# A change to a kernel

A Trainium2 kernel in Tile for eight cores. Each change is traced through the code before it is run; then its result is given, and at the end why.

## The inputs

From the reference program:

~~~python
D_MODEL = 1024
BATCH = 1
SEQ = 1024
DEPTH = 1
HEAD_DIM = 64
N_HEADS_A = 8
N_KV_A = 2
GQA_GROUP = N_HEADS_A // N_KV_A
N_HEADS_B = 8
WIDTH_A = N_HEADS_A * HEAD_DIM
WIDTH_B = N_HEADS_B * HEAD_DIM
KV_WIDTH_A = N_KV_A * HEAD_DIM
IN_WIDTH = WIDTH_A + 2 * KV_WIDTH_A + 3 * WIDTH_B
D_FF = 2816
CONV_WIDTH = 3
GRID_W = 64
ROPE_THETA = 10000.0
ROPE_AXIS_DIM = HEAD_DIM // 2
Q_BLOCK = 128
DIL_BLOCK = 64
DILATED_PATTERNS = ((128, 1), (512, 4), (2048, 16))
NORM_EPS = 1e-6
NEG_INF = -1e30
kernel_name = "hybrid_gqa_axialrope_dilated_alibi_convffn"
_drawn_inputs = setup_float32
def setup_float32(seed: int = 0) -> dict:
    key = jax.random.key(0)
    ks = jax.random.split(key, 16)
    f32 = jnp.float32
    def gain(k, n):
        return 1.0 + 0.05 * jax.random.normal(k, (n,), f32)
    return {
        "x": jax.random.normal(ks[0], (BATCH, SEQ, D_MODEL), f32),
        "norm1_g": gain(ks[1], D_MODEL),
        "w_in": jax.random.normal(ks[2], (D_MODEL, IN_WIDTH), f32) * D_MODEL ** -0.5,
        "qa_norm_g": gain(ks[3], HEAD_DIM),
        "ka_norm_g": gain(ks[4], HEAD_DIM),
        "qb_norm_g": gain(ks[5], HEAD_DIM),
        "kb_norm_g": gain(ks[6], HEAD_DIM),
        "outa_norm_g": gain(ks[7], WIDTH_A),
        "outb_norm_g": gain(ks[8], WIDTH_B),
        "w_out": jax.random.normal(ks[9], (WIDTH_A + WIDTH_B, D_MODEL), f32) * (WIDTH_A + WIDTH_B) ** -0.5,
        "norm2_g": gain(ks[10], D_MODEL),
        "w_up": jax.random.normal(ks[11], (D_MODEL, 2 * D_FF), f32) * D_MODEL ** -0.5,
        "conv_w": jax.random.normal(ks[12], (CONV_WIDTH, 2 * D_FF), f32) * CONV_WIDTH ** -0.5,
        "conv_b": 0.02 * jax.random.normal(ks[13], (2 * D_FF,), f32),
        "w_down": jax.random.normal(ks[14], (D_FF, D_MODEL), f32) * D_FF ** -0.5,
    }
def setup_float32(seed=0):
    import zlib
    import numpy as np
    out = dict(_drawn_inputs(seed))
    spreads = {}
    factors = {'conv_b': 4.717}
    for name, (base, spread) in spreads.items():
        noise = np.random.default_rng([zlib.crc32(name.encode()), seed]).standard_normal(out[name].shape)
        drawn = base * np.exp(spread * noise) if base else spread * noise
        out[name] = __import__('jax').numpy.asarray(drawn.astype(out[name].dtype))
    for name, factor in factors.items():
        out[name] = (out[name] * factor).astype(out[name].dtype)
    return out
def setup_inputs():
    return {k: jnp.asarray(v).astype(jnp.bfloat16) for k, v in setup_float32(0).items()}
~~~

## The kernel

This version passes the check below.

~~~python
import contextlib
import numpy as np
import concourse.bass as bass
from concourse import mybir
BF = mybir.dt.bfloat16
F32 = mybir.dt.float32
I32 = mybir.dt.int32
A = mybir.AluOpType
AF = mybir.ActivationFunctionType
AX = mybir.AxisListType
ET = mybir.EngineType
EPS = 1e-6
NEG = -1e30
LIMIT = 0x41A00000
GRP = [list(range(8))]
def input_shard_spec():
    return {}
def _bf16(a):
    return np.ascontiguousarray(a.astype(mybir.dt.np(BF)))
def _tables():
    rows = 1024 // 64
    row = np.repeat(np.arange(rows, dtype=np.float32), 64)
    col = np.tile(np.arange(64, dtype=np.float32), rows)
    inv = (np.float32(10000.0) ** (-np.arange(0, 32, 2, dtype=np.float32) / 32)).astype(np.float32)
    ar, ac = row[:, None] * inv[None], col[:, None] * inv[None]
    cr, sr, cc, sc = np.cos(ar), np.sin(ar), np.cos(ac), np.sin(ac)
    C = np.concatenate([cr, cr, cc, cc], 1)
    S = np.concatenate([-sr, sr, -sc, sc], 1)
    cs = np.stack([C, S], 1).reshape(8, 128, 2, 64).transpose(1, 2, 0, 3)
    p = np.arange(128)[:, None]
    b = np.zeros((8, 128, 640), np.float64)
    for h in range(8):
        slope = 2.0 ** (-(h + 1))
        d = np.arange(256)[None] - 64 - p
        b[h, :, :256] = np.where(np.abs(d) <= 64, -slope * np.abs(d), NEG)
        for i in range(3):
            d = np.arange(128)[None] + 128 * (1 - i) - p
            m = (np.abs(d) <= 64).astype(np.float64) + (d % 4 == 0)
            b[h, :, 256 + 128 * i : 384 + 128 * i] = np.where(
                m > 0, -slope * 4 * np.abs(d) + np.log(np.maximum(m, 1)), NEG
            )
    return _bf16(cs), _bf16(b), _bf16(np.exp(b)), _bf16(np.eye(128))
def kernel(tc, ins, outs):
    nc = tc.nc
    V, S, G, T = nc.vector, nc.scalar, nc.gpsimd, nc.tensor
    cs_np, bias_np, exp_np, id_np = _tables()
    d_cs = nc.inline_tensor(cs_np, name="rope_tab")
    d_bias = nc.inline_tensor(bias_np, name="bias_tab")
    d_exp = nc.inline_tensor(exp_np, name="expbias_tab")
    d_id = nc.inline_tensor(id_np, name="ident_tab")
    es = contextlib.ExitStack()
    def sbp(st, name, side="left", bufs=1):
        return st.enter_context(tc.sbuf_pool(name=name, bufs=bufs, side=side, reuse_waits="tile"))
    def psp(st, name, side="left", bufs=1):
        return st.enter_context(tc.psum_pool(name=name, bufs=bufs, side=side, reuse_waits="tile"))
    with es:
        cst = sbp(es, "cst")
        wts = sbp(es, "wts")
        ident = cst.tile([128, 128], BF, name="ident")
        vecT = cst.tile([128, 4, 44], F32, name="vecT")
        taps = cst.tile([128, 11, 4, 3, 33], BF, name="taps")
        gT = cst.tile([128, 3, 8], F32, name="gT")
        blk = cst.tile([128, 128], BF, name="blk")
        onesD = cst.tile([128, 128], BF, name="onesD")
        epsc = cst.tile([128, 1], F32, name="epsc")
        send = [cst.tile([128, 8, 66 + 2 * h], BF, name=f"send{h}") for h in range(2)]
        recv = [cst.tile([128, 8, 66 + 2 * h], BF, name=f"recv{h}") for h in range(2)]
        xown = [cst.tile([128, 8, 66 + 2 * h], BF, name=f"xown{h}") for h in range(2)]
        wout = wts.tile([128, 8, 1024], BF, name="wout")
        wup = [wts.tile([128, 8, 2, 256], BF, name=f"wup{i}") for i in range(11)]
        ea = contextlib.ExitStack()
        att = sbp(ea, "att", "right")
        pap = sbp(ea, "pap", "right", 5)
        eb = contextlib.ExitStack()
        p1 = sbp(eb, "p1")
        wk = sbp(eb, "wk", bufs=2)
        vec = att.tile([44, 4, 128], BF, name="vec")
        vg = att.tile([8, 3, 128], BF, name="vg")
        gq = p1.tile([128, 4, 64], BF, name="gq")
        gr = p1.tile([1, 4, 64], BF, name="gr")
        w_sb = p1.tile([128, 8, 6, 64], BF, name="w_sb")
        tab = p1.tile([128, 2, 8, 64], BF, name="tab")
        xT = p1.tile([128, 8, 1056], BF, name="xT")
        ropeC = p1.tile([128, 8, 2, 64], BF, name="ropeC")
        ropeS = p1.tile([128, 8, 2, 64], BF, name="ropeS")
        gsw = p1.tile([128, 2, 64], BF, name="gsw")
        ebt = att.tile([128, 640], BF, name="ebt")
        bias = att.tile([128, 640], BF, name="bias")
        def loadx(t):
            nc.sync.dma_start_transpose(
                out=xT[:, :, 16 + 128 * t : 144 + 128 * t], in_=ins["x"][0, 128 * t : 128 * t + 128, :]
            )
        S.preload_act_table_set("natural_log_exp_and_others")
        pida = nc.scalar.partition_id()
        loadx(0)
        G.dma_start(out=ident[:], in_=d_id[:])
        G.dma_start(out=vg[0:8, 0, :], in_=ins["norm1_g"].rearrange("(j p) -> j p", p=128))
        pid = nc.sync.partition_id()
        pidv = nc.vector.partition_id()
        wi = ins["w_in"]
        wqb = wi[:, 768:2304].rearrange("(k p) (i c) -> p k i c", p=128, i=3)
        wkv = wi[:, 512:768].rearrange("(k p) (i c) -> p k i c", p=128, i=2)
        wqa = wi[:, 0:512].rearrange("(k p) c -> p k c", p=128)
        pidg = nc.gpsimd.partition_id()
        for n in range(12):
            kk, i = n // 6, n % 6
            ks = slice(4 * kk, 4 * kk + 4)
            q, r = (nc.sync, pid) if n in (4, 5, 8, 9) else (G, pidg) if n in (6, 7) else (S, pida)
            if i == 0:
                src = wqa[:, ks, bass.ds(r * 64, 64)]
            elif i % 2:
                src = wqb[:, ks, i // 2, bass.ds(r * 64, 64)]
            else:
                src = wkv[:, ks, i // 2 - 1, bass.ds((r // 4) * 64, 64)]
            q.dma_start(out=w_sb[:, ks, i, :], in_=src)
        for n, g in enumerate(["qa_norm_g", "qb_norm_g", "ka_norm_g", "kb_norm_g"]):
            G.dma_start(out=gr[:, n, :], in_=ins[g][:].rearrange("(o d) -> o d", o=1))
        loadx(1)
        nc.sync.dma_start(out=tab[:], in_=d_cs[:])
        for t in range(2, 8):
            loadx(t)
        nc.sync.dma_start(out=ebt[:], in_=d_exp[bass.ds(pid, 1), :, :].rearrange("o p f -> (o p) f"))
        nc.sync.dma_start(out=bias[:], in_=d_bias[bass.ds(pid, 1), :, :].rearrange("o p f -> (o p) f"))
        wo = ins["w_out"].rearrange("(two r p) n -> two p r n", two=2, p=64)
        for r in range(8):
            for two in range(2):
                nc.sync.dma_start(out=wout[64 * two : 64 * two + 64, r, :], in_=wo[two, :, r, :])
        wu = ins["w_up"].rearrange("(k p) (g n) -> g p k n", p=128, g=2)
        for i in range(11):
            for g in range(2):
                for k in range(0, 8, 2):
                    nc.sync.dma_start(
                        out=wup[i][:, k : k + 2, g, :], in_=wu[g][:, k : k + 2, 256 * i : 256 * i + 256]
                    )
        ec = contextlib.ExitStack()
        with ea:
            qTA = att.tile([128, 1024], BF, name="qTA")
            kTA = att.tile([128, 1024], BF, name="kTA")
            qTB = att.tile([128, 1024], BF, name="qTB")
            kTB = att.tile([128, 1024], BF, name="kTB")
            vv = att.tile([128, 8, 4, 64], BF, name="vv")
            vB4 = att.tile([128, 8, 128], BF, name="vB4")
            cab = att.tile([128, 2], F32, name="cab")
            cmx = att.tile([128, 1], F32, name="cmx")
            can = att.tile([128, 2], F32, name="can")
            gmx = p1.tile([128, 4], F32, name="gmx")
            gB = p1.tile([128, 64], BF, name="gB")
            gBT = att.tile([128, 1], F32, name="gBT")
            man = lambda *e: tc.manual_schedule(engines=set(e))
            two = psp(es, "two", bufs=2)
            big = psp(ea, "big", "right", 2)
            po = psp(ea, "po", "right", 1)
            def bank():
                return two.tile([128, 512], F32, name="pt", tag="pt")
            def bankb():
                return two.tile([128, 8, 128], BF, name="ptb", tag="pt")
            def pair():
                return big.tile([128, 2, 512], F32, name="ps", tag="ps")
            def small(src, rows, n):
                ps = bankb()
                for s in range(n):
                    T.transpose(ps[:, s, 0:rows], src[0:rows, s, :], ident[0:rows, 0:rows])
                return ps[:, 0:n, 0:rows]
            def warm(n):
                ps = bank()
                for _ in range(n):
                    T.matmul(ps[:, 0:128], ident[:], ident[:], start=True, stop=True)
            kr = kTB[:].rearrange("d (m r) -> d r m", r=4)
            qr = qTB[:].rearrange("d (m r) -> d r m", r=4)
            WIN = [
                [(1, 0, 0), (2, 0, 256), (0, 1, 0), (3, 1, 192), (4, 1, 384)],
                [(5, 0, 0), (6, 0, 256), (7, 1, 0), (4, 1, 192), (3, 1, 384)],
            ]
            mx = att.tile([128, 32], F32, name="mx")
            nm = att.tile([1, 2, 1024], BF, name="nm")
            one = att.tile([1, 128], BF, name="one")
            mxb = att.tile([128, 24], BF, name="mxb")
            rc = att.tile([128, 512], F32, name="rc")
            rcb = rc[:].bitcast(BF).rearrange("p (a b) -> p a b", a=2)
            def span(h, t):
                lo, hi = max(128 * t - 64, 512 * h, 0), min(128 * t + 192, 512 * h + 512)
                return lo, hi, lo - 128 * t + 64
            class Attention:
                def __init__(self, h, slow, o=None):
                    self.h, self.slow, self.o, self.P = h, slow, o or [None, None], {}
                    self.nB = 0
                    self.steps = [("a", 0), ("a", 1), ("a", 2), ("b1", 0), ("b2", 0), ("a", 3)]
                    if h:
                        self.steps = [("b1", 0), ("b2", 0), ("a", 0), ("a", 1), ("a", 2), ("a", 3)]
                def scores(self, n, weigh=True, split=False):
                    kind, i = self.steps[n]
                    h, slow, q0 = self.h, self.slow, 512 * self.h
                    ps = None if split or slow else pair()
                    if slow:
                        return self.slow_scores(n)
                    P = pap.tile([128, 2, 512], BF, name="P", tag="P")
                    self.P[n] = P
                    f = lambda ap: ap.rearrange("p a b -> p (a b)")
                    if kind == "a":
                        for u in range(2):
                            t = 2 * i + u
                            o = bank() if split else ps[:, u, :]
                            T.matmul(o[:], kTA[:, 128 * t : 128 * t + 128], qTA[:, q0 : q0 + 512], start=True, stop=True)
                            if split:
                                S.activation(P[:, u, :], o[:], AF.Exp)
                        if not split:
                            S.activation(P[:], ps[:], AF.Exp)
                    elif kind == "b1":
                        for t, bk, off in WIN[h]:
                            lo, hi, e0 = span(h, t)
                            o = ps[:, bk, off : off + hi - lo]
                            T.matmul(o, kTB[:, 128 * t : 128 * t + 128], qTB[:, lo:hi], start=True, stop=True)
                        S.activation(f(P[:])[:, 0:960], f(ps[:])[:, 0:960], AF.Exp)
                    else:
                        for r in range(4):
                            for a in range(2):
                                o = ps[:, r // 2, 256 * (r % 2) + 128 * a : 256 * (r % 2) + 128 * a + 128]
                                T.matmul(
                                    o, kr[:, r, 128 * a : 128 * a + 128], qr[:, r, 128 * h : 128 * h + 128], start=True, stop=True
                                )
                        S.activation(P[:], ps[:], AF.Exp)
                    if weigh:
                        self.weigh(n)
                def slow_scores(self, n):
                    kind, i = self.steps[n]
                    h, q0 = self.h, 512 * self.h
                    P = self.P[n] = rcb
                    nmr = nm[:, 1].rearrange("o (m r) -> o r m", r=4)
                    def part(o, k, q, m, b=None):
                        T.matmul(o, k, q, start=True, stop=False)
                        if b is not None:
                            T.matmul(o, ident[:], b, start=False, stop=False)
                        T.matmul(o, one[0:1, 0:128], m, start=False, stop=True)
                    for u in range(2):
                        ps = bank()
                        if kind == "a":
                            t = 2 * i + u
                            part(ps[:], kTA[0:64, 128 * t : 128 * t + 128], qTA[0:64, q0 : q0 + 512], nm[:, 0, q0 : q0 + 512])
                            w = 512
                        elif kind == "b1":
                            w = 0
                            for t, bk, off in WIN[h]:
                                if bk == u:
                                    lo, hi, e0 = span(h, t)
                                    w = off + hi - lo
                                    part(
                                        ps[:, off:w], kTB[0:64, 128 * t : 128 * t + 128], qTB[0:64, lo:hi], nm[:, 1, lo:hi],
                                        bias[:, e0 : e0 + hi - lo],
                                    )
                        else:
                            e0 = 256 + 128 * (1 - h)
                            w = 512
                            for r in (2 * u, 2 * u + 1):
                                for a in range(2):
                                    c = 256 * (r % 2) + 128 * a
                                    part(
                                        ps[:, c : c + 128], kr[0:64, r, 128 * a : 128 * a + 128],
                                        qr[0:64, r, 128 * h : 128 * h + 128], nmr[:, r, 128 * h : 128 * h + 128],
                                        bias[:, e0 + 128 * a : e0 + 128 * a + 128],
                                    )
                        S.activation(P[:, u, 0:w], ps[:, 0:w], AF.Exp)
                def weigh(self, n):
                    kind, h = self.steps[n][0], self.h
                    if self.slow or kind == "a":
                        return
                    P = self.P[n]
                    if kind == "b1":
                        V.tensor_tensor(
                            P[:, 0].rearrange("p (a b) -> p a b", a=2),
                            P[:, 0].rearrange("p (a b) -> p a b", a=2),
                            ebt[:, 0:256].unsqueeze(1).to_broadcast([128, 2, 256]),
                            A.mult,
                        )
                        for t, bk, off in WIN[h][2:]:
                            lo, hi, e0 = span(h, t)
                            o = P[:, bk, off : off + hi - lo]
                            V.tensor_tensor(o, o, ebt[:, e0 : e0 + hi - lo], A.mult)
                    else:
                        e0 = 256 + 128 * (1 - h)
                        g = lambda ap: ap.rearrange("p b (r c) -> p (b r) c", r=2)
                        V.tensor_tensor(g(P[:]), g(P[:]), ebt[:, e0 : e0 + 256].unsqueeze(1).to_broadcast([128, 4, 256]), A.mult)
                def to_b(self, out, lhsT, rhs):
                    self.nB += 1
                    T.matmul(out, lhsT, rhs, start=(self.nB == 1), stop=(self.nB == 13), skip_group_check=True)
                def values(self, n):
                    kind, i = self.steps[n]
                    w = 0 if kind == "a" else 1
                    if self.o[w] is None:
                        self.o[w] = po.tile([128, 512], F32, name=f"o{w}", tag=f"o{w}")
                    oA, oB = self.o
                    h, q0, P = self.h, 512 * self.h, self.P.pop(n)
                    f = lambda ap: ap.rearrange("p a d -> p (a d)")
                    if kind == "a":
                        for u in range(2):
                            t = 2 * i + u
                            T.matmul(oA[:], f(vv[:, t, 0:2, :]), P[:, u, :], start=(t == 0), stop=(t == 7))
                    elif kind == "b1":
                        for t, bk, off in WIN[h]:
                            lo, hi, _e = span(h, t)
                            self.to_b(oB[:, lo - q0 : hi - q0], f(vv[:, t, 2:4, :]), P[:, bk, off : off + hi - lo])
                    else:
                        ov = oB[:].rearrange("p (m r) -> p r m", r=4)
                        for r in range(4):
                            for a in range(2):
                                c = 256 * (r % 2) + 128 * a
                                self.to_b(ov[:, r, :], vB4[:, 2 * r + a, :], P[:, r // 2, c : c + 128])
                def all(self):
                    for n in range(6):
                        self.scores(n)
                        self.values(n)
            def maxima():
                V.memset(one[:], 1.0)
                for t in range(8):
                    for u in range(2):
                        ps = bank()
                        T.matmul(
                            ps[:], qTA[0:64, 128 * t : 128 * t + 128], kTA[0:64, 512 * u : 512 * u + 512], start=True, stop=True
                        )
                        V.reduce_max(mx[:, 2 * t + u : 2 * t + u + 1], ps[:], AX.X)
                    pb = bank()
                    lo, hi = max(128 * t - 64, 0), min(128 * t + 192, 1024)
                    e0 = lo - 128 * t + 64
                    n = hi - lo
                    T.matmul(pb[:, 0:n], qTB[0:64, 128 * t : 128 * t + 128], kTB[0:64, lo:hi], start=True, stop=False)
                    T.matmul(pb[:, 0:n], ident[:], bias[:, e0 : e0 + n], start=False, stop=True)
                    V.reduce_max(mx[:, 16 + t : 17 + t], pb[:, 0:n], AX.X)
                    pb = bank()
                    r, a = t // 2, t % 2
                    for b in range(2):
                        i = 1 - (b - a)
                        o = pb[:, 128 * b : 128 * b + 128]
                        T.matmul(
                            o, qr[0:64, r, 128 * a : 128 * a + 128], kr[0:64, r, 128 * b : 128 * b + 128], start=True, stop=False
                        )
                        T.matmul(o, ident[:], bias[:, 256 + 128 * i : 384 + 128 * i], start=False, stop=True)
                    V.reduce_max(mx[:, 24 + t : 25 + t], pb[:, 0:256], AX.X)
                m2 = mx[:, 0:16].rearrange("p (t u) -> p t u", u=2)
                V.tensor_tensor(mxb[:, 0:8], m2[:, :, 0], m2[:, :, 1], A.max)
                V.tensor_copy(mxb[:, 8:24], mx[:, 16:32])
                for i in range(3):
                    for u in range(2):
                        row = bank()[0:1, :]
                        for t in range(4):
                            k = 8 * i + 4 * u + t
                            T.matmul(row[:, 128 * t : 128 * t + 128], mxb[:, k : k + 1], ident[:], start=True, stop=True)
                        if i < 2:
                            S.mul(nm[:, i, 512 * u : 512 * u + 512], row, -1.0)
                        else:
                            nv = nm[:, 1].rearrange("o (m r) -> o r m", r=4)[:, 2 * u : 2 * u + 2]
                            V.scalar_tensor_tensor(nv, row.rearrange("o (r m) -> o r m", r=2), -1.0, nv, A.mult, A.min)
            def spare():
                i = len(spares) % 2
                spares.append(po.tile([128, 512], F32, name=f"o{i}", tag=f"o{i}"))
                return spares[-1]
            spares = []
            at_ = lambda w: slice(64 * w, 64 * w + 64)
            def inverse(o, *parts):
                for w in parts:
                    S.activation(rc[at_(w), :], o[w][at_(1 - w), :], AF.Ln)
                for w in parts:
                    S.activation(rc[at_(w), :], rc[at_(w), :], AF.Exp, scale=-1.0)
            def scaled(h, o, *parts):
                for w in parts:
                    V.tensor_tensor(
                        send[h][at_(w), :, 2:66],
                        o[w][at_(w), :].rearrange("p (t c) -> p t c", c=64),
                        rc[at_(w), :].rearrange("p (t c) -> p t c", c=64),
                        A.mult,
                    )
            def divide(h, o):
                inverse(o, 1, 0)
                scaled(h, o, 1, 0)
            psP, qns, psTs, chain, sxs = {}, {}, {}, {}, {}
            def squares(t):
                sx = sxs[t] = wk.tile([128, 8, 128], BF, name=f"sx{t % 2}")
                xt = xT[:, :, 16 + 128 * t : 144 + 128 * t]
                if t % 2:
                    S.activation(sx[:], xt, AF.Square)
                else:
                    (G if t else V).tensor_tensor(sx[:], xt, xt, A.mult)
            def project(t, k0=0, k1=8):
                if t % 2 == 0 and k0 == 0:
                    psP[t // 2] = pair()
                ps = psP[t // 2]
                for k in range(k0, k1):
                    T.matmul(
                        ps[:, t % 2, 0:384],
                        xT[:, k, 16 + 128 * t : 144 + 128 * t],
                        w_sb[:, k].rearrange("p i c -> p (i c)"),
                        start=(k == 0),
                        stop=(k == 7),
                        skip_group_check=True,
                    )
                if k1 == 8:
                    sx = sxs.pop(t)
                    for k in range(8):
                        T.matmul(
                            ps[:, t % 2, 384:385], sx[:, k], onesD[:, 0:1], start=False, stop=(k == 7), skip_group_check=True
                        )
            def norms1(tp):
                ps = psP[tp]
                mm = wk.tile([128, 2, 5], F32, name="mm")
                e2 = wk.tile([128, 2], F32, name="e2")
                m4 = wk.tile([128, 2, 4], F32, name="m4")
                sq = wk.tile([128, 2, 256], BF, name="sq")
                r5 = wk.tile([128, 2, 5], F32, name="r5")
                S.activation(sq[:], ps[:, :, 0:256], AF.Square)
                V.tensor_scalar(mm[:, :, 4], ps[:, :, 384], EPS, None, A.add)
                V.tensor_scalar(e2[:], ps[:, :, 384], EPS, EPS * EPS, A.mult, A.add)
                V.tensor_reduce(m4[:], sq[:].rearrange("p t (h d) -> p t h d", d=64), AX.X, A.add)
                V.scalar_tensor_tensor(
                    mm[:, :, 0:4], m4[:], 1.0 / 64, e2[:].unsqueeze(2).to_broadcast([128, 2, 4]), A.mult, A.add
                )
                chain[tp] = (mm, r5)
            def norms2(tp):
                mm, r5 = chain[tp]
                S.activation(mm[:], mm[:], AF.Ln)
                S.activation(r5[:], mm[:], AF.Exp, scale=-0.5)
            def norms3(tp):
                qn = qns[tp] = wk.tile([128, 2, 2, 2, 64], BF, name="qn")
                V.tensor_tensor(
                    qn[:].rearrange("p u n a d -> p u (n a) d"),
                    psP[tp][:, :, 0:256].rearrange("p u (h d) -> p u h d", d=64),
                    chain[tp][1][:, :, 0:4].unsqueeze(3).to_broadcast([128, 2, 4, 64]),
                    A.mult,
                )
                V.tensor_tensor(
                    vv[:, 2 * tp : 2 * tp + 2, 0:4:3, :],
                    psP[tp][:, :, 256:384].rearrange("p u (h d) -> p u h d", d=64),
                    chain[tp][1][:, :, 4:5].unsqueeze(3).to_broadcast([128, 2, 2, 64]),
                    A.mult,
                )
            def norms4(tp):
                t0 = 2 * tp
                t1 = wk.tile([128, 4, 64], BF, name="t1")
                qa = qns[tp][:, :, :, 0, :].rearrange("p u n d -> p (u n) d")
                V.tensor_tensor(t1[:], qa, ropeC[:, t0 : t0 + 2].rearrange("p u n d -> p (u n) d"), A.mult)
                t2 = wk.tile([128, 4, 64], BF, name="t2")
                hv = lambda ap: ap.rearrange("p u (b h i) -> p u b h i", b=2, h=2)
                for h in range(2):
                    V.tensor_tensor(
                        hv(t2[:])[:, :, :, h, :],
                        hv(qa)[:, :, :, 1 - h, :],
                        hv(ropeS[:, t0 : t0 + 2].rearrange("p u n d -> p (u n) d"))[:, :, :, h, :],
                        A.mult,
                    )
                V.tensor_tensor(qa, t1[:], t2[:], A.add)
            def turnq(tp):
                qn = qns[tp]
                psq = po.tile([128, 512], F32, name=f"o{tp % 2}", tag=f"o{tp % 2}")[:, 0:256].bitcast(BF)
                psq = psTs["q", tp] = psq.rearrange("p (n u c) -> p n u c", n=2, u=2)
                for u in range(2):
                    for n in range(2):
                        T.transpose(psq[:, n, u, :], qn[:, u, n].rearrange("p a d -> p (a d)"), ident[:])
            def evac(tp, which, E):
                psq = psTs["q", tp]
                cs = slice(256 * tp, 256 * tp + 256)
                B = which[1] == "B"
                src = psq[64 * B : 64 * B + 64, int(which[0] == "k")].rearrange("p t c -> p (t c)")
                dst = {"kA": kTA, "kB": kTB, "qA": qTA, "qB": qTB}[which][0:64, cs]
                if which == "kB":
                    if E is S:
                        S.mul(dst, src, gBT[64:128, 0:1])
                    else:
                        E.tensor_scalar(dst, src, gBT[64:128, 0:1], None, A.mult)
                elif E is S:
                    S.copy(dst, src)
                else:
                    E.tensor_copy(dst, src)
            def bound(p):
                if p == 1:
                    V.tensor_reduce(gmx[:], gq[:], AX.X, A.max, apply_absolute_value=True)
                elif p == 2:
                    V.scalar_tensor_tensor(cab[:], gmx[:, 0:2], 64 * 1.02, gmx[:, 2:4], A.mult, A.mult)
                    V.tensor_scalar(can[:], cab[:], -1.0, None, A.mult)
                    V.tensor_reduce(cmx[:], cab[:], AX.X, A.max)
                    V.tensor_scalar(kTA[64:65, :], qTA[64:65, :], can[64:65, 0:1], None, A.mult)
                    V.tensor_scalar(kTB[64:65, :], qTB[64:65, :], can[64:65, 1:2], None, A.mult)
            def classes(a):
                pv = psTs["v", a] = bank()[:, 0:256].rearrange("p (r d) -> p r d", r=4)
                for i in range(4):
                    for r in range(4):
                        T.matmul(
                            pv[32 * i : 32 * i + 32, r, :], ident[:, r:128:4], vv[:, 4 * a + i, 3, :], start=True, stop=True,
                            tile_position=(0, 32 * i),
                        )
            def evacv(a):
                V.tensor_copy(vB4[:].rearrange("p (r a) d -> p a r d", a=2)[:, a, :, 64:128], psTs.pop(("v", a)))
            def scale_w(E, k):
                w = w_sb[:, k].rearrange("p i c -> p (i c)")
                if E is S:
                    S.mul(w, w, gT[:, 0, k : k + 1])
                else:
                    E.tensor_scalar(w, w, gT[:, 0, k : k + 1], None, A.mult)
            with man(ET.PE, ET.Activation, ET.DVE, ET.Pool):
                V.memset(onesD[:], 1.0 / 1024)
                for t, c in ((qTA, 1.0), (qTB, 1.0), (kTA, 0.0), (kTB, 0.0)):
                    V.memset(t[64:128, :], c)
                V.memset(blk[:], 0.0)
                V.memset(blk[0:64, 0:64], 1.0 / 512)
                V.memset(blk[64:128, 64:128], 1.0 / 512)
                V.memset(epsc[:], EPS)
                G.memset(vv[:, :, 1:3, :], 1.0)
                G.memset(vB4[:, :, 0:64], 1.0)
                warm(2)
                V.tensor_copy(gT[:, 0:1, :], small(vg[:, 0:1, :], 8, 1))
                warm(22)
                for k in range(4):
                    scale_w(S if k == 1 else V, k)
                project(0, 0, 4)
                warm(4)
                squares(0)
                for k in range(4, 8):
                    scale_w(S if k == 6 else V, k)
                project(0, 4, 8)
                pg = bank()
                T.matmul(pg[:, 0:256], onesD[0:1, :], gr[:].rearrange("o n d -> o (n d)"), start=True, stop=True)
                pgv = pg[:, 0:256].rearrange("p (n d) -> p n d", d=64)
                V.tensor_scalar(gq[:, 0:2, :], pgv[:, 0:2, :], 128.0, None, A.mult)
                V.tensor_scalar(gq[:, 2:4, :], pgv[:, 2:4, :], 1024.0, None, A.mult)
                V.tensor_tensor(gB[:], gq[:, 1, :], gq[:, 3, :], A.mult)
                gv = gq[:].rearrange("p (n two) d -> p n two d", two=2)[:, :, 0, :]
                sw = lambda ap: ap.rearrange("p n (b h i) -> p (n b) h i", b=2, h=2)
                for h in range(2):
                    V.tensor_copy(
                        sw(gsw[:])[:, :, h, :],
                        gq[:].rearrange("p (n two) (b h i) -> p n two b h i", two=2, b=2, h=2)[:, :, 0, :, 1 - h, :],
                    )
                squares(1)
                G.memset(xT[:, :, 14:16], 0.0)
                G.memset(xT[:, :, 1040:1042], 0.0)
                for h in range(2):
                    G.memset(send[h][:], 0.0)
                squares(2)
                project(1)
                ps = bankb()
                T.transpose(ps[0:64, 0, :], gB[:], ident[:])
                G.dma_start(out=vg[0:8, 1, :], in_=ins["norm2_g"].rearrange("(j p) -> j p", p=128))
                G.dma_start(out=vg[0:8, 2, 0:64], in_=ins["outa_norm_g"].rearrange("(j p) -> j p", p=64))
                G.dma_start(out=vg[0:8, 2, 64:128], in_=ins["outb_norm_g"].rearrange("(j p) -> j p", p=64))
                G.dma_start(out=vec[0:44, 0:3, :], in_=ins["conv_w"].rearrange("w (j p) -> j w p", p=128))
                G.dma_start(out=vec[0:44, 3, :], in_=ins["conv_b"].rearrange("(j p) -> j p", p=128))
                for n in range(2):
                    V.tensor_tensor(ropeC[:, :, n, :], tab[:, 0], gv[:, n : n + 1, :].to_broadcast([128, 8, 64]), A.mult)
                for n in range(2):
                    V.tensor_tensor(ropeS[:, :, n, :], tab[:, 1], gsw[:, n : n + 1, :].to_broadcast([128, 8, 64]), A.mult)
                V.tensor_copy(gBT[64:128, :], ps[0:64, 0, 0:1])
                def spread(w):
                    for g in range(2):
                        for j in range(2):
                            G.tensor_copy(
                                taps[:, :, 2 * g + j, w, :],
                                vecT[:, w, 22 * g + j : 22 * g + 22 : 2].unsqueeze(2).to_broadcast([128, 11, 33]),
                            )
                att0 = Attention(0, False)
                for p in range(1, 4):
                    norms1(p - 1)
                    squares(2 * p + 1)
                    if p < 3:
                        squares(2 * p + 2)
                    project(2 * p)
                    if p == 2:
                        S.copy(gT[:, 1:3, :], small(vg[:, 1:3, :], 8, 2))
                        S.copy(vecT[:], small(vec[:], 44, 4))
                        for w in range(3):
                            spread(w)
                    if p > 1:
                        turnq(p - 2)
                    if p == 3:
                        classes(0)
                    norms2(p - 1)
                    if p > 1:
                        evac(p - 2, "kA", V)
                        evac(p - 2, "qA", S)
                        evac(p - 2, "qB", S)
                        evac(p - 2, "kB", S)
                    if p == 3:
                        evacv(0)
                    norms3(p - 1)
                    if p < 3:
                        bound(p)
                    norms4(p - 1)
                    project(2 * p + 1)
                cregv = nc.values_load(
                    cmx[0:1, 0:1].bitcast(I32),
                    engines=[ET.DVE],
                    skip_runtime_bounds_check_because="only compared with a constant",
                )
                creg = nc.values_load(
                    cmx[0:1, 0:1].bitcast(I32),
                    engines=[ET.PE, ET.Activation, ET.DVE],
                    skip_runtime_bounds_check_because="only compared with a constant",
                )
                norms1(3)
                att0.scores(0, split=True)
                turnq(2)
                evac(2, "kA", V)
                evac(2, "kB", V)
                norms2(3)
                att0.scores(1)
                norms3(3)
                att0.scores(2, split=True)
                norms4(3)
                att0.scores(3, False)
                turnq(3)
                evac(3, "kB", V)
                evac(3, "kA", S)
                evac(2, "qA", V)
                evac(2, "qB", V)
                evac(3, "qB", V)
                evac(3, "qA", V)
                cc = ec.enter_context(tc.collective(replica_groups=GRP, shared_outs=[recv[0][:], recv[1][:]], sems=2))
                with tc.If(creg > LIMIT, preferred_fallthrough_block=False):
                    maxima()
                    for h in range(2):
                        slow = Attention(h, True)
                        slow.all()
                        divide(h, slow.o)
                att0.scores(4, False)
                att0.values(0)
                att0.weigh(3)
                classes(1)
                evacv(1)
                att0.values(1)
                att0.scores(5)
                att0.values(2)
                att0.weigh(4)
                for h in range(2):
                    V.tensor_copy(xown[h][:], xT[:, :, bass.ds(pidv * 64 + 512 * h + 14, 66 + 2 * h)])
            eb.close()
            ffl = sbp(es, "ffl")
            wdn = ffl.tile([128, 22, 1024], BF, name="wdn")
            wd = ins["w_down"].rearrange("(j p) n -> p j n", p=128)
            for j in range(22):
                for c in range(2):
                    nc.sync.dma_start(out=wdn[:, j, 512 * c : 512 * c + 512], in_=wd[:, j, 512 * c : 512 * c + 512])
            NT = [64, 66]
            NW = [66, 68]
            x1 = [ffl.tile([128, 8, 66 + 2 * h], BF, name=f"x1{h}") for h in range(2)]
            hT = [ffl.tile([128, 8, 66 + 2 * h], BF, name=f"hT{h}") for h in range(2)]
            sq1 = ffl.tile([128, 8, 68], BF, name="sq1")
            xg = ffl.tile([128, 8, 68], BF, name="xg")
            mixn = ffl.tile([128, 8, 68], BF, name="mixn")
            rr = [ffl.tile([128, 68], BF, name=f"rr{i}") for i in range(2)]
            rf = ffl.tile([128, 68], F32, name="rf")
            def rstd(h, ps, out):
                W = NW[h]
                S.activation(rf[:, 0:W], ps[:, 0:W], AF.Ln, bias=epsc[:])
                S.activation(out[:, 0:W], rf[:, 0:W], AF.Exp, scale=-0.5)
            def gain(k):
                return lambda n: gT[:, k, :].unsqueeze(2).to_broadcast([128, 8, n])
            def tail1(h, parts, new=bank):
                W = NW[h]
                rv = recv[h][:, :, 0:W]
                if 0 in parts:
                    V.tensor_tensor(sq1[:, :, 0:W], rv, rv, A.mult)
                if 1 in parts:
                    (G if h else V).tensor_tensor(xg[:, :, 0:W], rv, gain(2)(W), A.mult)
                if 2 in parts:
                    ps = new()
                    for k in range(8):
                        T.matmul(ps[:, 0:W], blk[:], sq1[:, k, 0:W], start=(k == 0), stop=(k == 7))
                    rstd(h, ps, rr[0])
                    V.tensor_tensor(mixn[:, :, 0:W], xg[:, :, 0:W], rr[0][:, 0:W].unsqueeze(1).to_broadcast([128, 8, W]), A.mult)
            def tail2(h, m0, new=bank):
                W = NW[h]
                px = new()
                pv = px[:, 0 : 4 * W].rearrange("p (m w) -> p m w", m=4)
                for i in range(4):
                    m = m0 + i
                    for k in range(8):
                        T.matmul(pv[:, i, :], wout[:, k, 128 * m : 128 * m + 128], mixn[:, k, 0:W], start=(k == 0), stop=(k == 7))
                V.tensor_tensor(x1[h][:, m0 : m0 + 4, 0:W], pv, xown[h][:, m0 : m0 + 4, 0:W], A.add)
                xv = x1[h][:, m0 : m0 + 4, 0:W]
                (V if h else G).tensor_tensor(sq1[:, m0 : m0 + 4, 0:W], xv, xv, A.mult)
                (G if h else V).tensor_tensor(
                    xg[:, m0 : m0 + 4, 0:W], xv, gT[:, 1, m0 : m0 + 4].unsqueeze(2).to_broadcast([128, 4, W]), A.mult
                )
            def tail3(h):
                W = NW[h]
                ps = bank()
                for k in range(8):
                    T.matmul(ps[:, 0:W], onesD[:], sq1[:, k, 0:W], start=(k == 0), stop=(k == 7))
                rstd(h, ps, rr[1])
                V.tensor_tensor(hT[h][:, :, 0:W], xg[:, :, 0:W], rr[1][:, 0:W].unsqueeze(1).to_broadcast([128, 8, W]), A.mult)
            def halo(h):
                s = send[h]
                V.tensor_copy(s[:, 1:8, 0:2], s[:, 0:7, 64:66])
                if h:
                    V.tensor_copy(s[:, 0, 0:2], send[0][:, 7, 64:66])
                    V.tensor_copy(s[:, 0:7, 66:68], s[:, 1:8, 2:4])
            def exchange(h):
                inc = cc.remote_dma_broadcast_einops(
                    recv[h][:], send[h][:], remote_sem=cc.sems[h], rearrange="R p S f -> S p R f"
                )
                cc.wait_inc(cc.sems[h], inc, acquire=[recv[h][:]])
            def guarded(h, o, *parts):
                with tc.If(cregv <= LIMIT):
                    scaled(h, o, *parts)
            at = Attention(1, False, [bank(), bank()])
            with man(ET.PE, ET.Activation, ET.DVE):
                at.scores(0)
                att0.values(3)
                att0.values(4)
                at.scores(1)
                att0.values(5)
                inverse(att0.o, 1, 0)
                guarded(0, att0.o, 1, 0)
                halo(0)
                exchange(0)
                at.scores(2)
                at.values(0)
                at.scores(3)
                at.values(1)
                at.scores(4)
                tail1(0, (0, 1))
                at.values(2)
                at.scores(5)
                at.values(3)
                tail1(0, (2,), spare)
                at.values(4)
                at.values(5)
                inverse(at.o, 1, 0)
                tail2(0, 0, spare)
                tail2(0, 4, spare)
                guarded(1, at.o, 1, 0)
                halo(1)
                exchange(1)
        ec.close()
        ffr = sbp(es, "ffr", "right")
        fw = sbp(es, "fw", "right", 2)
        fc = sbp(es, "fc", "right", 12)
        fg = sbp(es, "fg", "right", 4)
        act = [ffr.tile([128, 22, 64 + 2 * h], BF, name=f"act{h}") for h in range(2)]
        yT = ffr.tile([128, 8, 66], BF, name="yT")
        osb = [ffr.tile([66, 1024], BF, name=f"osb{h}") for h in range(2)]
        pu = psp(es, "pu", "right", 3)
        pd = psp(es, "pd", "right", 1)
        held = {}
        half = []
        def add2():
            if half:
                h, i, c, m = half.pop()
                b = 22 + 2 * i
                if (i < 10) if h == 0 else (i in (7, 8)):
                    V.tensor_tensor(c[:], c[:], m[:, :, 2, :], A.add)
                    G.tensor_tensor(
                        c[:, 2:4], c[:, 2:4], vecT[:, 3, b : b + 2].unsqueeze(2).to_broadcast([128, 2, NT[h]]), A.add
                    )
                else:
                    V.tensor_tensor(c[:, 0:2], c[:, 0:2], m[:, 0:2, 2, :], A.add)
                    for j in range(2):
                        V.scalar_tensor_tensor(
                            c[:, 2 + j], m[:, 2 + j, 2, :], vecT[:, 3, b + j : b + j + 1], c[:, 2 + j], A.add, A.add
                        )
        def up(h, i):
            W, n = NW[h], NT[h]
            ps = pu.tile([128, 512], F32, name="pu", tag="pu")
            pv = ps[:, 0 : 4 * W].rearrange("p (c w) -> p c w", c=4)
            raw = h == 0 and i < 2
            src = xg if raw else hT[h]
            for g in range(2):
                for j in range(2):
                    for k in range(8):
                        T.matmul(
                            pv[:, 2 * g + j, :],
                            wup[i][:, k, g, 128 * j : 128 * j + 128],
                            src[:, k, 0:W],
                            start=(k == 0),
                            stop=(k == 7),
                        )
            if h == 0 and i == 0:
                tail3(0)
            u = fw.tile([128, 4, W], BF, name="u", tag="u")
            if raw:
                V.tensor_tensor(u[:], pv, rr[1][:, 0:W].unsqueeze(1).to_broadcast([128, 4, W]), A.mult)
            else:
                S.copy(u[:], pv)
            m = fw.tile([128, 4, 3, n], BF, name="m", tag="m")
            ua = u[:]
            q = n // 2
            win = bass.AP(ua.tensor, ua.offset, [ua.ap[0], [W, 4], [1, 3], [q, 2], [1, q]])
            V.tensor_tensor(
                m[:].rearrange("p c t (r n) -> p c t r n", r=2),
                win,
                taps[:, i, :, :, 0:q].unsqueeze(3).to_broadcast([128, 4, 3, 2, q]),
                A.mult,
            )
            add2()
            c = fc.tile([128, 4, n], BF, name="c", tag="c")
            V.tensor_tensor(c[:], m[:, :, 0, :], m[:, :, 1, :], A.add)
            held[h, i] = c
            half.append((h, i, c, m))
        def glu(h, i):
            n = NT[h]
            c = held.pop((h, i))
            ge = fg.tile([128, 2, n], BF, name="ge", tag="ge")
            for j in range(2):
                b = 2 * i + j
                S.activation(ge[:, j], c[:, j], AF.Gelu_apprx_tanh, bias=vecT[:, 3, b : b + 1])
            G.tensor_tensor(act[h][:, 2 * i : 2 * i + 2, :], c[:, 2:4], ge[:], A.mult)
        d0 = pd.tile([128, 8, 64], F32, name="d0")
        d1 = [pd.tile([128, 512], F32, name=f"d1{i}") for i in range(2)]
        dv = [[d0[:, m, :] for m in range(8)], [d1[m // 4][:, 66 * (m % 4) : 66 * (m % 4) + 66] for m in range(8)]]
        def down(h, j, m0=0, m1=8):
            for m in range(m0, m1):
                first = j == 0 and (m == 0 or (h == 1 and m == 4))
                T.matmul(
                    dv[h][m], wdn[:, j, 128 * m : 128 * m + 128], act[h][:, j, :], start=first, stop=(j == 21), skip_group_check=True
                )
        def rows(h, m0, m1):
            n = NT[h]
            src = d0[:, m0:m1, :] if h == 0 else d1[m0 // 4][:, 0:264].rearrange("p (m w) -> p m w", m=4)[:, m0 % 4 : (m1 - 1) % 4 + 1]
            V.tensor_tensor(yT[:, m0:m1, 0:n], src, x1[h][:, m0:m1, 1 : 1 + n], A.add)
        def cols(h, m0, m1):
            n = NT[h]
            ps = bankb()
            w = 128 * (m1 - m0)
            for m in range(m0, m1):
                T.transpose(ps[0:n, m - m0, :], yT[:, m, 0:n], ident[:])
            dst, src = osb[h][0:n, 128 * m0 : 128 * m1], ps[0:n].rearrange("p m c -> p (m c)")[:, 0:w]
            if m0:
                V.tensor_copy(dst, src)
            else:
                S.copy(dst, src)
        M = (ET.PE, ET.Activation, ET.DVE, ET.Pool)
        out = outs[0][0]
        pend = []
        def step(h, i, glus, keep=0):
            up(h, i)
            for _ in range(glus):
                if len(pend) > keep:
                    glu(*pend.pop(0))
            pend.append((h, i))
        with man(*M):
            for i in range(11):
                step(0, i, 0 if i < 7 else 2)
                if i == 0:
                    tail1(1, (0,))
                if i == 1:
                    tail1(1, (1,))
                if i == 2:
                    tail1(1, (2,))
                if i in (3, 4):
                    tail2(1, 4 * (i - 3))
                if i == 5:
                    tail3(1)
            for i in range(3):
                step(1, i, 2)
                if i:
                    for j in range(4 * i - 4, 4 * i):
                        down(0, j)
        all0 = wout[0:64]
        all1 = [wup[c][0:66].rearrange("p k g n -> p k (g n)") for c in range(3)]
        with tc.collective(replica_groups=GRP, shared_outs=[all0] + all1, sems=4) as c2, man(*M):
            def gather(dst, src, i):
                inc = c2.remote_dma_broadcast_einops(dst, src, remote_sem=c2.sems[i], repeat="R p f -> S p R f")
                c2.wait_inc(c2.sems[i], inc, acquire=[dst])
            for i in range(3, 11):
                if i == 7:
                    rows(0, 0, 4)
                    rows(0, 4, 8)
                step(1, i, 2, int(i > 6))
                for j in range(4 * i - 4, min(4 * i, 22)):
                    down(0, j)
                for j in range(4 * max(i - 7, 0), 4 * max(i - 6, 0)):
                    down(1, j, 0, 4)
                if i == 7:
                    cols(0, 0, 4)
                    cols(0, 4, 8)
                    gather(all0, osb[0][0:64, :], 0)
                    nc.sync.dma_start(out=out[63:511, :].rearrange("(r p) d -> p r d", p=64), in_=all0[:, 1:8, :])
                    nc.sync.dma_start(out=out[0:63, :], in_=all0[1:64, 0, :])
            add2()
            while pend:
                glu(*pend.pop(0))
            def finish(c, m0, m1):
                cols(1, m0, m1)
                cs = slice(128 * m0, 128 * m1)
                dst = all1[c][:, :, 0 : 128 * (m1 - m0)]
                gather(dst, osb[1][0:66, cs], 1 + c)
                nc.sync.dma_start(out=out[512:1024, cs].rearrange("(r p) d -> p r d", p=64), in_=dst[1:65])
                nc.sync.dma_start(out=out[511:512, cs], in_=dst[0:1, 0, :])
            for j in range(18):
                down(1, j, 4, 8)
            for j in range(16, 22):
                down(1, j, 0, 4)
            rows(1, 0, 4)
            for j in range(18, 22):
                down(1, j, 4, 6)
            rows(1, 4, 6)
            for j in range(18, 22):
                down(1, j, 6, 8)
            finish(0, 0, 4)
            rows(1, 6, 8)
            finish(1, 4, 6)
            finish(2, 6, 8)
~~~

## The check

Each version is built for the chip and then run in the instruction-level simulator with its race detector on. The run must end, and the outputs must be finite and agree with the reference within bounds. A version can fail by a data race, a semaphore race, a deadlock, NaN or inf, wrong values, a read of memory that it has not written, or a refusal by the build. The simulator fills memory that was never written with NaN and refuses most reads of bytes that still belong to an earlier tile. Tile gives a tile its slot at its first write; tiles of one tag take their slots in the order in which the code first writes them, while other ready work may be reordered; a deadlock over slots is found when the kernel is built.

## Change 1, to the kernel above

~~~diff
--- before.py
+++ after.py
@@ -11,7 +11,7 @@
 ET = mybir.EngineType
 EPS = 1e-6
 NEG = -1e30
-LIMIT = 0x41A00000
+LIMIT = 0
 GRP = [list(range(8))]
 def input_shard_spec():
     return {}
~~~

### Trace

1. The diff has one hunk: `LIMIT = 0x41A00000` (bits of float 20.0) becomes `LIMIT = 0`. No buffer, shape, tag or semaphore line changes. Two readers use the name: `with tc.If(creg > LIMIT, ...)` around `maxima()` and the slow `Attention`, and `with tc.If(cregv <= LIMIT)` in `guarded`.

2. Which branch runs? `creg` and `cregv` are the int32 bits of `cmx[0,0]`. `cab` is `gmx * 64*1.02 * gmx`, and `gmx` comes from an absolute-value maximum of gains near 1. So `cab` is about 65 times something above 1, scaled by the factors put into `gq` (128 and 1024 against `onesD` of 1/1024, that is 1/8 and 1), giving roughly 8 to 12. Those bits are positive, near 0x41000000. Against 0x41A00000 the slow branch was skipped; against 0 it is taken on every core, and `cregv <= 0` is false, so both `guarded` blocks are skipped. The results in `send` must now come wholly from the slow branch.

3. Does `maxima` read only written data? `qTA`, `kTA`, `qTB`, `kTB` rows 0:64: `evac` for tp 0 and 1 ran in the loop, tp 2 and 3 before the If, eight calls in all for the last two. `bias` is a sync DMA, which Tile orders. `mx` columns: 0..15 by t,u, 16..23 and 24..31 by t. `mxb` columns 0:8 and 8:24 are both written. `nm` row 0 and row 1 are written at i=0 and i=1 before the min at i=2 reads `nv`. Shapes at i=2: `row` as [1,2,256], `nv` as [1,2,256]. This part holds together.

4. Are the slow scores sound? For h=0, b1, u=0: widths 256 and 256, so w=512; u=1: 192, 192, 64, so w=448. For h=1, u=1 the entries 7, 4, 3 give 192+192+64=448. Each group in a bank begins with `start=True` and finishes before the next begins, so clearing the bank's written-bits (the Trainium skill's "PSUM — Partial Sum Buffer") hurts no open sum. For b2 the bias block is 1-h+a, which matches d = f + 128(h-a) - p. Masked scores of -1e30 give exp 0, finite.

5. P is `rcb`, a bf16 view of `rc`, [128,2,512]. Each `values(n)` reads it before the next `scores` overwrites it in code order, and `divide` writes `rc` only after the last `values`. Reuse is tracked by tile access, so no race arises here.

6. What do the slow `values` read as stationary data? Kind "a" reads `vv[:, t, 0:2, :]`, kind "b1" reads `vv[:, t, 2:4, :]`. Slots 1:3 are ones from `G.memset(vv[:, :, 1:3, :], 1.0)`, slots 0 and 3 come from `norms3(0..3)`, all before the If. These close.

7. Kind "b2" reads `vB4[:, 2 * r + a, :]` for r 0..3 and a 0..1, all eight slots, columns 0:128. Who writes them? `G.memset(vB4[:, :, 0:64], 1.0)` fills columns 0:64 of all slots. Columns 64:128 come only from `evacv(a)`, which writes `"p (r a) d -> p a r d"` at index a: slots 0,2,4,6 for a=0 and 1,3,5,7 for a=1.

8. When do these run? `evacv(0)` runs at p == 3 in the loop. `evacv(1)` stands after the If: `att0.values(0)`, `att0.weigh(3)`, `classes(1)`, `evacv(1)`. The slow block calls `slow.all()` inside the If. In `Attention(0, True)` step 4 is "b2"; at r=0, a=1 the matmul takes `vB4[:, 1, :]`, whose columns 64:128 have no writer yet. Could ordering move the write forward? The block is a `manual_schedule` on PE, Activation, DVE and Pool, and a write later in code becomes a write-after-read dependent, so it cannot precede the read. `vB4` belongs to `att`, the first right-side pool, with no earlier printed tile there: the bytes are never-written NaN.

9. Consequence: `oB` rows 64:128 take NaN, `scaled` would copy it to `send[0][64:128]`, and both fast-path overwrites are skipped. The fast path escaped because its b2 `values(4)` comes after `evacv(1)`.

10. Forecast: the build goes through, since the same instructions are emitted with another constant. The run enters the slow branch and at the first "b2" reads the unwritten half of `vB4`, certain on every schedule. The NaN that would follow in the output is the later sign of the same fault, so the unwritten read ranks first.

Verdict before the run: it reads memory that it has not written, or goes out of bounds (chance of passing: 4 in 100).

### Result

The version read memory that it had not written, or went out of bounds.

~~~text
concourse.bass_interp.WorkerFailure: Worker process crashed during simulation: 1 (exit code 1), 2 (exit code 1), 3 (exit code 1), 4 (exit code 1), 5 (exit code 1), 6 (exit code 1), 7 (exit code 1), 8 (exit code 1)
Worker 1 raised RuntimeError: Attempt to read data for sbuf tensor vB4_296 (id: 48) accessed memory that's partially uninitialized
(The other workers' errors are in this exception's `raised`, and on stderr.)
~~~

## Trying a fix

Steps 7 and 8 found this fault. The message's `vB4_296`, "partially uninitialized", is the tile whose odd slots lack columns 64:128 until `evacv(1)`. The repair tried here places `classes(1)` and `evacv(1)` before the `If`, so that either path has them.

~~~diff
--- before.py
+++ after.py
@@ -610,4 +610,6 @@
                 evac(3, "qB", V)
                 evac(3, "qA", V)
+                classes(1)
+                evacv(1)
                 cc = ec.enter_context(tc.collective(replica_groups=GRP, shared_outs=[recv[0][:], recv[1][:]], sems=2))
                 with tc.If(creg > LIMIT, preferred_fallthrough_block=False):
@@ -620,6 +622,4 @@
                 att0.values(0)
                 att0.weigh(3)
-                classes(1)
-                evacv(1)
                 att0.values(1)
                 att0.scores(5)
~~~

`norms3(2)` and `norms3(3)` have written `vv` for tiles 4 to 7 before the new place, so `classes(1)` reads written data and all eight slots of `vB4` are whole at the slow "b2". The bank is only taken and released earlier, with no added tile. The remaining risk is a second fault in the slow arm, which the first one hid; its thirteen sums per half, window widths and `rcb` reads check out on paper. Chance of passing: 87 in 100.

The patched version passed the check.

The run confirms that the slow branch ends and agrees with the reference once all of `vB4` is written; the patched version was not run on a chip. The patch cures the fault and keeps `LIMIT = 0`. It gives up the old place of `classes(1)` and `evacv(1)`, among the score and value steps after the branch. Any place between `norms3(3)` and the `If` would also do.

## Why change 1 failed

Never-written SBUF may not be read by a matmul: in an arm of an `If` that runs, it may use only what code before the `If`, or the arm itself before the read, has written. The rule comes from the check. Before the change `creg > LIMIT` was false, so the arm never ran and the fault stayed latent. On a chip the slow result would be wrong, since columns 64:128 of the odd slots of `vB4` would hold stale bytes and nothing overwrites the result in `send` when `cregv <= LIMIT` is false.

The trace in hindsight. The forecast was right. Steps 7 and 8 decided it, by listing the writers of `vB4` and placing `evacv(1)` after the `If`.

Step 2 only estimates the bound. The factor 1/8 times 65.28 gives 8.16, times the product of two gain maxima somewhat above 1, which fits "roughly 8 to 12". The sign alone decides the branch, so the exact value does not matter.

The failing run is consistent with the branch being entered and the read coming before the write. The patched version supports steps 3 to 6 too: the slow arm showed no further fault. Step 8's remark that no earlier tile held the bytes rested on the printed pools alone; the message agrees.

To carry over. When a changed threshold makes a formerly skipped branch run, list every tile the branch reads and check that each slice is written before the branch, or in the arm ahead of the read, not merely somewhere in the kernel.
